# A change to a kernel

A Trainium2 kernel in Tile. Each change is traced through the code before it is run; then its result is given, and at the end why.

## The inputs

From the reference program:

~~~python
D_MODEL = 1024
BATCH = 1
SEQ = 512
DEPTH = 1
D_MIX = 2 * D_MODEL
D_ML = D_MIX // 2
N_ML_HEADS = 4
ML_HEAD_DIM = D_ML // N_ML_HEADS
QK_CONV = 4
ML_CHUNK = 128
D_CV = D_MIX - D_ML
CV_KERNEL = 31
N_IN = 2 * D_ML + D_ML + D_ML + 2 * N_ML_HEADS + 2 * D_CV
D_FF = ((8 * D_MODEL // 3 + 127) // 128) * 128
FFN_KERNEL = 3
N_MOD = 6
EPS = 1e-6
kernel_name = "hymba_style_mlstm_conformer_convffn_block"
_drawn_inputs = setup_inputs
def setup_inputs(seed: int = 0) -> dict:
    key = jax.random.key(seed)
    ks = jax.random.split(key, 24)
    def nrm(k, shape, scale):
        return jax.random.normal(k, shape, jnp.float32) * scale
    def gain(k, shape):
        return 1.0 + nrm(k, shape, 0.05)
    Ly = DEPTH
    fbias = jnp.linspace(3.0, 6.0, N_ML_HEADS, dtype=jnp.float32)[None, :] + nrm(ks[9], (Ly, N_ML_HEADS), 0.1)
    return {
        "x": nrm(ks[0], (BATCH, SEQ, D_MODEL), 1.0),
        "c": nrm(ks[1], (BATCH, D_MODEL), 1.0),
        "ada_w": nrm(ks[2], (Ly, D_MODEL, N_MOD * D_MODEL), 0.5 * D_MODEL ** -0.5),
        "ada_b": nrm(ks[3], (Ly, N_MOD * D_MODEL), 0.02),
        "mix_pre_g": gain(ks[4], (Ly, D_MODEL)),
        "mix_post_g": gain(ks[5], (Ly, D_MODEL)),
        "w_in": nrm(ks[6], (Ly, D_MODEL, N_IN), D_MODEL ** -0.5),
        "qk_conv_w": nrm(ks[7], (Ly, QK_CONV, 2 * D_ML), QK_CONV ** -0.5),
        "qk_conv_b": nrm(ks[8], (Ly, 2 * D_ML), 0.02),
        "igate_b": nrm(ks[10], (Ly, N_ML_HEADS), 0.1),
        "fgate_b": fbias,
        "ml_norm_g": gain(ks[11], (Ly, D_ML)),
        "cv_dw_w": nrm(ks[12], (Ly, CV_KERNEL, D_CV), CV_KERNEL ** -0.5),
        "cv_dw_b": nrm(ks[13], (Ly, D_CV), 0.02),
        "cv_ln_g": gain(ks[14], (Ly, D_CV)),
        "cv_ln_b": nrm(ks[15], (Ly, D_CV), 0.02),
        "w_out": nrm(ks[16], (Ly, D_MIX, D_MODEL), D_MIX ** -0.5),
        "ffn_pre_g": gain(ks[17], (Ly, D_MODEL)),
        "ffn_post_g": gain(ks[18], (Ly, D_MODEL)),
        "ffn_up": nrm(ks[19], (Ly, D_MODEL, 2 * D_FF), D_MODEL ** -0.5),
        "ffn_conv_w": nrm(ks[20], (Ly, FFN_KERNEL, 2 * D_FF), FFN_KERNEL ** -0.5),
        "ffn_conv_b": nrm(ks[21], (Ly, 2 * D_FF), 0.02),
        "ffn_down": nrm(ks[22], (Ly, D_FF, D_MODEL), D_FF ** -0.5),
    }
def setup_inputs(seed=0):
    import zlib
    import numpy as np
    out = dict(_drawn_inputs(seed))
    spreads = {}
    factors = {'mix_pre_g': 3.764,
     'mix_post_g': 3.507,
     'qk_conv_b': 64.0,
     'igate_b': 200.0,
     'ml_norm_g': 5.96,
     'cv_dw_b': 6.54,
     'cv_ln_g': 4.35,
     'cv_ln_b': 22.314,
     'ffn_pre_g': 3.004,
     'ffn_post_g': 3.99,
     'ffn_conv_b': 7.391}
    for name, (base, spread) in spreads.items():
        noise = np.random.default_rng([zlib.crc32(name.encode()), seed]).standard_normal(out[name].shape)
        drawn = base * np.exp(spread * noise) if base else spread * noise
        out[name] = __import__('jax').numpy.asarray(drawn.astype(out[name].dtype))
    for name, factor in factors.items():
        out[name] = (out[name] * factor).astype(out[name].dtype)
    return out
~~~

## The kernel

This version passes the check below. Parts that the changes do not touch are left out, as marked.

~~~python
from contextlib import ExitStack, contextmanager
import numpy as np
import concourse.bass as bass
import concourse.tile as tile
from concourse import mybir
from concourse._compat import with_exitstack
from concourse.masks import make_identity
F32 = mybir.dt.float32
F32R = mybir.dt.float32r
BF16 = mybir.dt.bfloat16
AF = mybir.ActivationFunctionType
ALU = mybir.AluOpType
PSUM = bass.MemoryType.PSUM
P = 128
D = 1024
T = 512
KT = D // P
NT = T // P
H = 4
DH = 256
DFF = 2816
NF = DFF // P
CK = 31
LATER = 100000
EPS = 1e-6
SLOTS = 44
ADAS = 2
SIDE = 5
WARM = (3, 8, 8, 2, 10)
CVS = 4
WSLOTS = 20
RAWS = 2
VEC = {}
# ... lines 34 to 41 left out
NVEC = _n
MIX = [*range(6), *range(8, 14), 6, 7, 14, 15]
@with_exitstack
def decoder_layer(ctx, tc, w_glu0, x, c, adaT, vecs, w_glu, w_qko, w_v0, w_v, w_out, w_up, w_down, out):
    nc = tc.nc
    V, S, G, PE = nc.vector, nc.scalar, nc.gpsimd, nc.tensor
    const = ctx.enter_context(tc.tile_pool(name="const", bufs=1))
    slots = ctx.enter_context(tc.tile_pool(name="slots", bufs=SLOTS))
    wpool = ctx.enter_context(tc.tile_pool(name="wpool", bufs=WSLOTS))
    raws = ctx.enter_context(tc.tile_pool(name="raws", bufs=RAWS))
    upool = ctx.enter_context(tc.tile_pool(name="upool", bufs=1))
    dram = ctx.enter_context(tc.tile_pool(name="dram", bufs=1, space=bass.MemoryType.DRAM))
    adas = ctx.enter_context(tc.tile_pool(name="adas", bufs=ADAS))
    small = ctx.enter_context(tc.tile_pool(name="small", bufs=6))
    psum = ctx.enter_context(tc.tile_pool(name="psum", bufs=1, space=PSUM))
    early_pool = tc.tile_pool(name="early", bufs=2)
    early_raws = early_pool.__enter__()
    @contextmanager
    def in_order():
        traced = nc.cur_bb.bb.instructions
        first = traced[-1]
        yield
        a = next(i for i in reversed(range(len(traced))) if traced[i] is first) + 1
        last = {}
        for ins in traced[a:]:
            if ins.engine in (V.engine, S.engine, G.engine):
                if ins.engine in last:
                    tc.add_manual_dep(ins, last[ins.engine].name, mybir.DependencyInfo(mybir.DependencyClass.NoSync, mybir.DependencyReason.DATA),
                                      reason="program order")
                last[ins.engine] = ins
    def slot(name, dt=F32):
        return slots.tile([P, T], dt, tag="t", name=name)
    def mmbank(name):
        return psum.tile([P, T], F32, tag="mm", bufs=4, name=name)
    def atbank(name):
        return psum.tile([P, T], F32, tag="at", bufs=2, name=name)
    cspool = tc.tile_pool(name="cspool", bufs=1, space=PSUM)
    cps = cspool.__enter__().tile([P, D], F32, name="cps")
    cvpool = []
    def cvbank(name):
        return cvpool[0].tile([P, T], F32, tag="cv", name=name)
    ident = const.tile([P, P], F32, name="ident")
    make_identity(nc, ident)
    ones = const.tile([P, P], F32, name="ones")
    V.memset(ones, 1.0)
    tri = const.tile([P, P], F32, name="tri")
    G.affine_select(out=tri, in_=ones, pattern=[[1, P]], compare_op=ALU.is_ge, fill=0.0, base=0, channel_multiplier=-1)
    cmask = const.tile([P, P], F32, name="cmask")
    V.memset(cmask, 0.0)
    G.affine_select(out=cmask, in_=cmask, pattern=[[1, P]], compare_op=ALU.is_ge, fill=1e30, base=0, channel_multiplier=-1)
    zero = const.tile([P, 1], F32, name="zero")
    V.memset(zero, 0.0)
    mhalf = const.tile([P, NT], F32, name="mhalf")
    V.memset(mhalf, -0.5)
    vec = const.tile([P, NVEC], F32, name="vec")
    cb = const.tile([P, D], F32, name="cb")
    crow = slots.tile([P, T], F32, tag="t", name="crow"), slots.tile([P, T], F32, tag="t", name="crow")
    for hf in range(2):
        nc.sync.dma_start(crow[hf][:1, :], c[hf * T : (hf + 1) * T].rearrange("(a n) -> a n", a=1))
    xn = [[slot(f"xn{tt}_{hf}") for hf in range(2)] for tt in range(NT)]
    def x_load(tts):
        for tt in tts:
            for hf in range(2):
                (nc.scalar if hf else nc.sync).dma_start(xn[tt][hf], x[tt * P : (tt + 1) * P, hf * T : (hf + 1) * T])
    x_load(range(2))
    FIRST = VEC["mix_pre_g"][1]
    def vcol(name, i):
        a = VEC[name][0] + i
        return vec[:, a : a + 1]
    def vcols(name, i, n):
        a = VEC[name][0] + i
        return vec[:, a : a + n]
    first_silu = const.tile([P, 1], F32, name="first_silu")
    S.activation(first_silu, zero, AF.Silu)
    for hf in range(2):
# ... lines 117 to 119 left out
    mod = const.tile([P, 48], F32, name="mod")
    spare = []
    cvw = const.tile([P, CK * KT], F32, name="cvw")
    ghalf = const.tile([P, KT], F32, name="ghalf")
    def ada_block(i, behind):
        if i % 6 < 4 and 24 <= i < 40:
            r = spare[0][:, 2 * (i % 6) : 2 * (i % 6) + 2, :].rearrange("p j t -> p (j t)")
        else:
            r = adas.tile([P, D], F32, tag="ada", name=f"ada_{i}")
        nc.scalar.dma_start(r, adaT[i // 2][:, (i % 2) * D : (i % 2 + 1) * D])
        junk = small.tile([P, D], BF16, tag="junk", bufs=1, name=f"junk_{i}")
        t = V.scalar_tensor_tensor(out=junk, in0=r, scalar=1.0, in1=cb, op0=ALU.mult, op1=ALU.mult, accum_out=mod[:, i : i + 1])
        tc.add_manual_dep(t.ins, behind.ins.name, mybir.DependencyInfo(mybir.DependencyClass.NoSync, mybir.DependencyReason.DATA),
                          reason="order on VectorE")
    def ada_done(a, b):
        V.tensor_tensor(out=mod[:, a:b], in0=mod[:, a:b], in1=vcols("ada_b", a, b - a), op=ALU.add)
    def w_split(src, name, pool=None, tag="w", eng=None):
        n = src.shape[1]
        pool = pool or wpool
        hi = pool.tile([P, T], F32R, tag=tag, name=f"{name}h")
        lo = pool.tile([P, T], F32R, tag=tag, name=f"{name}l")
        S.activation(hi[:, :n], src, AF.Copy)
        (eng or G).tensor_tensor(out=lo[:, :n], in0=src, in1=hi[:, :n].bitcast(F32), op=ALU.subtract)
        return hi, lo
    def w_load(view, name, pool=None, tag="w"):
        n = view.shape[1]
        r = raws.tile([P, 2048], F32, tag="raw", name=name)
        nc.sync.dma_start(r[:, :n], view)
        return [w_split(r[:, a : min(a + T, n)], f"{name}_{a}", pool, tag) for a in range(0, n, T)]
    def blk(pieces, b):
        hi, lo = pieces[b // 4]
        a = (b % 4) * P
        return hi[:, a : a + P], lo[:, a : a + P]
    def mm3(ps, a, b, start, stop, again=False):
        for i, (l, r) in enumerate(((a[0], b[0]), (a[0], b[1]), (a[1], b[0]))):
            PE.matmul(ps, l, r, start=start and i == 0, stop=stop and i == 2, skip_group_check=again)
    def colsum(acc, n, name):
        ps = atbank(name)
        for i in range(n // P):
            PE.matmul(ps[:, i : i + 1], acc[:, i * P : (i + 1) * P], ones[:, :1], start=True, stop=True)
        return ps
    def bcast(col, n, name, bank=atbank):
        ps = bank(name)
        for i in range(n // P):
            PE.matmul(ps[:, i * P : (i + 1) * P], col[:, i : i + 1].to_broadcast([P, P]), ident, start=True, stop=True)
        return ps
    def rms_bcast(ps, n, scale, name, bank=atbank):
        m = n // P
        t = small.tile([P, NT], F32, tag="rt", name=f"{name}_t")
        V.tensor_scalar(out=t[:, :m], in0=ps[:, :m], scalar1=scale, scalar2=EPS, op0=ALU.mult, op1=ALU.add)
        r = small.tile([P, NT], F32, tag="rr", name=f"{name}_r")
        G.tensor_tensor(out=r[:, :m], in0=t[:, :m], in1=mhalf[:, :m], op=ALU.pow)
        return bcast(r, n, f"{name}_b", bank)
    def rms_factor(acc, n, scale, name):
        return rms_bcast(colsum(acc, n, f"{name}_s"), n, scale, name)
    RD = float(D) ** 0.5
    first = []
    def first_load(k):
        r = (raws if k % 4 < 2 else early_raws).tile([P, 2048], F32, tag="raw", name=f"ada{k}")
        for i in range(2):
            nc.sync.dma_start(r[:, i * D : (i + 1) * D], adaT[k][:, i * D : (i + 1) * D])
        first.append(r)
    first_load(0)
    nc.sync.dma_start(vec[:, :FIRST], vecs[:, :FIRST])
    def turn_x(j, tt):
        PE.transpose(xT_ps[j][:, tt * P : (tt + 1) * P], xn[tt][j // NT][:, j % NT * P : (j % NT + 1) * P], ident)
    xT_ps = [mmbank(f"xT{j}") if j % 6 < 4 else atbank(f"xT{j}") for j in range(KT)]
    def x_scale(tt, xs):
        for hf in range(2):
            if hf or tt == NT - 1:
                S.activation(xn[tt][hf], xn[tt][hf], AF.Identity, scale=xs[:, 1:])
            else:
                V.tensor_scalar(out=xn[tt][hf], in0=xn[tt][hf], scalar1=xs[:, 1:], scalar2=None, op0=ALU.mult)
            for i in range(NT if hf == 0 else 2):
                turn_x(NT * hf + i, tt)
    def keep_busy(n, j=5):
        for _ in range(n):
            PE.transpose(xT_ps[j][:, 3 * P :], ident, ident)
# ... lines 198 to 202 left out
    for tt in range(NT):
        xsq = small.tile([P, 2], F32, tag="adap", name=f"xsq{tt}")
        V.scalar_tensor_tensor(out=xjunks[1], in0=xn[tt][1], scalar=1.0, in1=xn[tt][1], op0=ALU.mult, op1=ALU.mult, accum_out=xsq[:, 1:])
        S.activation(xjunks[0], xn[tt][0], AF.Square, accum_out=xsq[:, :1])
        xs = small.tile([P, 2], F32, tag="gsk", name=f"xs{tt}")
# ... lines 208 to 217 left out
    bp1 = const.tile([P, KT], F32, name="bp1")
    G.tensor_scalar(out=bp1, in0=vcols("ada_b", 0, 2 * KT).rearrange("p (j two) -> p j two", two=2)[:, :, 0], scalar1=1.0, scalar2=None,
                    op0=ALU.add)
    g32 = const.tile([P, KT], F32, name="g32")
    G.tensor_scalar(out=g32, in0=vcols("mix_pre_g", 0, KT), scalar1=RD, scalar2=None, op0=ALU.mult)
    xr = [slot(f"xr{j}") for j in range(KT)]
    for j in range(6, KT):
        for tt in range(NT):
# ... lines 226 to 228 left out
    def x_out(j, eng):
        if eng is S:
            S.activation(xr[j], xT_ps[j], AF.Copy)
        else:
            V.tensor_copy(xr[j], xT_ps[j])
    def u_tiles(name):
        hi = upool.tile([P, KT, T], F32R, tag="uh", name=f"{name}h")
        lo = upool.tile([P, KT, T], F32R, tag="ul", name=f"{name}l")
        return hi, lo, [(hi[:, j, :], lo[:, j, :]) for j in range(KT)]
    _, _, u = u_tiles("u")
    def make_u(j, src, n, gs, sh, rb, hi, lo, name):
        t = slots.tile([P, T], F32, tag="t", name=f"{name}t")[:, :n]
        V.scalar_tensor_tensor(out=t, in0=src, scalar=gs, in1=rb, op0=ALU.mult, op1=ALU.mult)
        S.activation(hi, t, AF.Identity, bias=sh)
        V.scalar_tensor_tensor(out=lo, in0=t, scalar=sh, in1=hi.bitcast(F32), op0=ALU.add, op1=ALU.subtract)
# ... lines 244 to 246 left out
    def glu_weights(i):
        glu_w[i] = w_load(w_glu[i], f"wglu{i}")
    banks0 = [mmbank(f"glu{i}") if i < 4 else atbank(f"glu{i}") for i in range(G0)]
    def part_sum(k, i):
        if i == 0:
            parts[k] = small.tile([P, 2], F32, tag="adap", name=f"adap{k}"), small.tile([P, 2], F32, tag="gsk", name=f"gsk{k}")
        part = parts[k][0]
        junk = small.tile([P, D], BF16, tag="junk", bufs=1, name=f"junk{k}_{i}")
        V.scalar_tensor_tensor(out=junk, in0=first[k][:, i * D : (i + 1) * D], scalar=1.0, in1=cps, op0=ALU.mult, op1=ALU.mult,
                               accum_out=part[:, i : i + 1])
    def part_gains(k):
        part, gsk = parts[k]
        V.tensor_scalar(out=gsk[:, :1], in0=part[:, :1], scalar1=bp1[:, k : k + 1], scalar2=g32[:, k : k + 1], op0=ALU.add, op1=ALU.mult)
        V.tensor_scalar(out=gsk[:, 1:], in0=part[:, 1:], scalar1=vcol("ada_b", 2 * k + 1), scalar2=None, op0=ALU.add)
    parts = {}
    rows0 = {}
    def w_rows(k):
        rows0[k] = adas.tile([P, D], F32, tag="ada", name=f"wglu0_{k}")
        nc.sync.dma_start(rows0[k][:, : G0 * P], w_glu0[k])
    def w_part(k, a, n):
        wk.append(w_split(rows0[k][:, a : a + n], f"wglu0_{k}_{a}"))
    def glu_pass(ps, i, p):
        a, b = ((0, 0), (1, 0), (0, 1))[p]
        PE.matmul(ps, blk(wk, i)[a], u[k][b], start=k == 0 and p == 0, stop=k == KT - 1 and p == 1)
    for k in range(KT):
# ... lines 272 to 281 left out
        hi, lo = u[k]
        if k == 0:
# ... lines 284 to 292 left out
            w_part(k, T, (G0 - 4) * P)
            V.tensor_scalar(out=xr[0], in0=xT_ps[0], scalar1=sc, scalar2=sh, op0=ALU.mult, op1=ALU.add)
            for j, eng in ((6, S), (4, V), (7, S), (5, S)):
                x_out(j, eng)
            G.tensor_tensor(out=lo, in0=xr[k], in1=hi.bitcast(F32), op=ALU.subtract)
            for i, p in ((0, 0), (1, 0), (0, 1), (2, 0), (1, 1), (3, 0), (2, 1), (4, 0), (3, 1), (5, 0), (4, 1), (5, 1)):
                glu_pass(banks0[i], i, p)
            for i, ps in enumerate(banks0):
                glu_pass(ps, i, 2)
        else:
            w_part(k, 0, T)
            w_part(k, T, (G0 - 4) * P)
# ... lines 305 to 307 left out
            sc, sh = parts[k][1][:, :1], parts[k][1][:, 1:]
            S.activation(hi, xr[k], AF.Identity, scale=sc, bias=sh)
            S.activation(xr[k], xr[k], AF.Identity, scale=sc, bias=sh)
            (V if k == KT - 1 else G).tensor_tensor(out=lo, in0=xr[k], in1=hi.bitcast(F32), op=ALU.subtract)
            if k < KT - 1:
                for p in range(3):
                    for i, ps in enumerate(banks0):
                        glu_pass(ps, i, p)
            else:
                for i, ps in enumerate(banks0):
                    glu_pass(ps, i, 0)
# ... lines 319 to 331 left out
    vpool = ctx.enter_context(tc.tile_pool(name="vpool", bufs=2))
    cvs = ctx.enter_context(tc.tile_pool(name="cvs", bufs=CVS))
    cvpool.append(ctx.enter_context(tc.tile_pool(name="cvpool", bufs=2, space=PSUM)))
    cvx = [None] * KT
    def glu_gate(i):
        t = slot(f"gt{i}")
        S.activation(t, glu_ps[i, 1], AF.Tanh, scale=0.5)
        V.scalar_tensor_tensor(out=t, in0=t, scalar=1.0, in1=glu_ps[i, 0], op0=ALU.add, op1=ALU.mult)
        cvx[i] = t
    def proj(ps, pieces, off):
        for k in range(KT):
            mm3(ps, blk(pieces, off + k), u[k], k == 0, k == KT - 1)
# ... lines 344 to 353 left out
    gz = const.tile([P, NT, 2 * H], F32, name="gz")
    GB = 2 * H
    def make_v(h):
        n = DH + (0 if h else GB)
        wv = []
        for q in range(0, KT, 4):
            r = raws.tile([P, 2048], F32, tag="raw", name=f"wv{h}_{q}")
            nc.sync.dma_start(r[:, : 4 * n], w_v[h - 1, q // 4] if h else w_v0[q // 4])
            if h:
                for i in range(2):
                    hi, lo = w_split(r[:, i * 2 * n : (i + 1) * 2 * n], f"wv{h}_{q + i}")
                    wv += [(hi[:, :n], lo[:, :n]), (hi[:, n:], lo[:, n:])]
            else:
                wv += [tuple(w[:, :n] for w in w_split(r[:, i * n : (i + 1) * n], f"wv{h}_{q + i}")) for i in range(4)]
        va = vpool.tile([P, 2 * T + 8], F32, tag="vh", name=f"v{h}").rearrange("p (c n) -> p c n", c=NT)
# ... lines 369 to 371 left out
        for tt, ps in enumerate(banks):
# ... lines 373 to 380 left out
    def conv4(ps, i, name):
        t = slot(f"{name}c")
        w = lambda tap: vcol("qk_conv_w", tap * 16 + i)
        S.activation(t, ps, AF.Identity, bias=vcol("qk_conv_b", i), scale=w(3))
        for d in range(1, 4):
            last_e[0] = V.scalar_tensor_tensor(out=t[:, d:], in0=ps[:, : T - d], scalar=w(3 - d), in1=t[:, d:], op0=ALU.mult, op1=ALU.add)
        S.activation(t, t, AF.Silu)
        return t
    hy = [None] * (2 * KT)
    heads = {}
    def head_load(h):
        pieces = []
        for part in range(3):
            pieces += w_load(w_qko[3 * h + part], f"wqko{h}_{part}")
        heads[h] = (pieces, [], [], [])
# ... lines 396 to 410 left out
    def attention(h):
        _, qs, ks, so = heads[h]
# ... lines 413 to 420 left out
        ssq = small.tile([P, NT], F32, tag="ssq", name=f"ssq{h}")
        dm = small.tile([P, NT], F32, tag="dm", name=f"dm{h}")
        hn = [slot(f"hn{h}_{i}") for i in range(2)]
        for tt in range(NT):
# ... lines 425 to 428 left out
            junk = small.tile([P, DH], BF16, tag="junk2", bufs=2, name=f"junko{h}_{tt}")
# ... lines 430 to 435 left out
        rd = small.tile([P, NT], F32, tag="rd", name=f"rd{h}")
        fac = small.tile([P, NT], F32, tag="fac", name=f"fac{h}")
# ... lines 438 to 443 left out
        for tt in range(NT):
# ... lines 445 to 459 left out
    for _ in make_v(0):
        pass
    def g16(name):
        return const.tile([P, NT, H], F32, name=name)
    fpre = gz[:, :, H : 2 * H]
    fa, fe, fu, fl, fr, lf = (g16(f"g_{i}") for i in ("fa", "fe", "fu", "fl", "fr", "lf"))
# ... lines 466 to 474 left out
    OFF = [0, 512, 896, 1152]
    NS = [T - cc * P for cc in range(NT)]
    PLACE = [(0, 0), (1, 0), (2, 0), (1, 384)]
    def head_tiles(name, dt, three=None):
        three = three or [slots.tile([P, T], dt, tag="t", name=f"{name}{i}") for i in range(3)]
        return [three[s][:, a : a + n] for (s, a), n in zip(PLACE, NS)]
    E = [None] * H
    LO = 32
    Mhl = const.tile([P, T], F32R, name="Mhl")
    G.memset(Mhl.bitcast(F32), 0.0)
    pick = const.tile([P, H], F32R, name="pick")
# ... lines 486 to 488 left out
    def make_E(h):
        mb = atbank(f"Mb{h}")
        PE.matmul(mb, pick[:, h : h + 1].to_broadcast([P, P]), Mhl, start=True, stop=True)
        md = slot(f"Md{h}")
        V.tensor_tensor(out=md.rearrange("p (t m) -> p t m", t=NT), in0=mb.rearrange("p (t m) -> p t m", t=NT),
                        in1=cmask[:, None, :].to_broadcast([P, NT, P]), op=ALU.add)
        E[h] = head_tiles(f"E{h}", F32)
        for cc in range(NT):
            b = ga[:, cc, h : h + 1]
            S.activation(E[h][cc][:, :P], md[:, cc * P : (cc + 1) * P], AF.Exp, bias=b, scale=-1.0)
            if cc < NT - 1:
                S.activation(E[h][cc][:, P:], mb[:, (cc + 1) * P :], AF.Exp, bias=b, scale=-1.0)
# ... lines 501 to 505 left out
    for d in range(NT):
        PE.matmul(fv[:, d:, :], ones if d else tri, lf[:, : NT - d, :], start=d == 0, stop=d == NT - 1)
    Fc, ga = g16("Fc"), g16("ga")
    V.tensor_copy(Fc, fv)
# ... lines 510 to 513 left out
    for tt in range(NT):
        PE.transpose(aps[:H, tt * P : (tt + 1) * P], ga[:, tt, :], ident)
    Mr = slot("Mr")[:H, :]
    V.tensor_tensor_scan(out=Mr, data0=aps[:H, :], data1=zero[:H, :].to_broadcast([H, T]), initial=0.0, op0=ALU.max, op1=ALU.max)
    S.activation(Mhl[:H, :], Mr, AF.Copy)
# ... lines 519 to 522 left out
    for tt in range(NT):
# ... lines 524 to 529 left out
    RD = float(D) ** 0.5
    gains = const.tile([P, 4 * KT], F32, name="gains")
    rows_d = [dram.tile([D], F32, tag=f"row{i}", name=f"row_d{i}") for i in range(4)]
    def send_rows(a, n, queue=nc.scalar):
        ps = mmbank(f"gT{a}") if a == KT else atbank(f"gT{a}")
        PE.transpose(ps[:n, :P], gains[:, a : a + n], ident)
        t = slot(f"gTs{a}")[:, :P]
        V.tensor_copy(t[:n, :], ps[:n, :P])
        for i in range(n // KT):
            queue.dma_start(rows_d[a // KT + i].rearrange("(j p) -> j p", p=P), t[i * KT : (i + 1) * KT, :])
    def row(i, make, name, queue=nc.scalar):
        rows = make(name) if make is not cvtile else [make(f"{name}r{hf}") for hf in range(2)]
        for hf, r in enumerate(rows):
            queue.dma_start(r, rows_d[i][hf * T : (hf + 1) * T].partition_broadcast(P))
        return rows
    def gain(i, first, g):
        V.scalar_tensor_tensor(out=gains[:, i * KT : (i + 1) * KT], in0=mod[:, first : first + KT], scalar=RD, in1=vcols(g, 0, KT),
                               op0=ALU.mult, op1=ALU.mult)
    x1_d = [[dram.tile([P, T], F32, tag=f"x1d{tt}_{hf}", name=f"x1d{tt}_{hf}") for hf in range(2)] for tt in range(NT)]
    def cvtile(name):
        return cvs.tile([P, T], F32, tag="cvs", name=name)
    def sq_sum(src, col, name):
        junk = small.tile([P, T], BF16, tag="junk", bufs=1, name=f"{name}junk")
        S.activation(junk, src, AF.Square, accum_out=col)
    last_factor = [None]
    def token_factor(sq, name):
        t = small.tile([P, 1], F32, tag="tt", name=f"{name}t")
        last_factor[0] = V.tensor_scalar(out=t, in0=sq[:, :1], scalar1=sq[:, 1:2], scalar2=D * EPS, op0=ALU.add, op1=ALU.add)
        r = small.tile([P, 1], F32, tag="tr", name=f"{name}r")
        G.tensor_tensor(out=r, in0=t, in1=mhalf[:, :1], op=ALU.pow)
        return r
    def tok(tt):
        return slice(tt * P, (tt + 1) * P)
    KA = 8
    sc2 = mod[:, 24:40].rearrange("p (j two) -> p j two", two=2)
    msq = const.tile([P, 2 * NT], F32, name="msq")
    def wo_rows(hf, g):
        return w_load(w_out[hf, g], f"wo{hf}_{g}")
    mixa = [mmbank(f"mixa{tt}") for tt in range(NT)]
    def mix_first(n):
        if n % 4 == 0:
            wo[0] = wo_rows(0, n // 4)
        k = MIX[n]
        for tt, ps in enumerate(mixa):
            mm3(ps, (hy[k][0][:, tok(tt)], hy[k][1][:, tok(tt)]), wo[0][n % 4], n == 0, n == 2 * KT - 1)
    ys = [None] * KT
    ysum = const.tile([P, T], F32, name="ysum")
    ysq = const.tile([P, T], F32, name="ysq")
    def behind(ins, anchor):
        tc.add_manual_dep(ins.ins, anchor.ins.name, mybir.DependencyInfo(mybir.DependencyClass.NoSync, mybir.DependencyReason.DATA),
                          reason="order on an engine")
    def conv_tile(j, every=CK):
# ... lines 582 to 585 left out
        for d in range(1, SIDE + 1):
            t = cvs.tile([P, T], F32, tag="cvs", name=f"cs{j}_{d}")
# ... lines 588 to 614 left out
    FREE = 5
    tc.cur_priority += LATER
    for j in range(FREE):
        for _ in conv_tile(j):
            pass
    tc.cur_priority -= LATER
    def taps():
        for j in range(FREE, KT):
            yield from conv_tile(j, 5)
            yield
    paced = taps()
    def pace():
        tc.cur_priority += LATER
        next(paced, None)
        tc.cur_priority -= LATER
    def norm_mean():
        tot = cvbank("ytot")
        PE.matmul(tot, ones, ysum, start=True, stop=True)
        dm = cvtile("ydm")
        V.scalar_tensor_tensor(out=dm, in0=tot, scalar=-1.0 / P, in1=ysum, op0=ALU.mult, op1=ALU.add)
        S.activation(dm, dm, AF.Square, scale=KT**-0.5)
        V.tensor_tensor(out=ysq, in0=ysq, in1=dm, op=ALU.add)
        for j in range(KT):
            V.scalar_tensor_tensor(out=ys[j], in0=tot, scalar=-1.0 / D, in1=ys[j], op0=ALU.mult, op1=ALU.add)
    yr = []
    def norm_sums():
        yr.append(colsum(ysq, T, "ry_s"))
    def norm_rows():
        yb = rms_bcast(yr[0], T, 1.0 / D, "ry", cvbank)
        for j in range(KT):
            V.tensor_tensor(out=ys[j], in0=ys[j], in1=yb, op=ALU.mult)
            S.activation(ys[j], ys[j], AF.Silu, bias=vcol("cv_ln_b", j), scale=vcol("cv_ln_g", j))
            hi, lo = slot(f"yh{j}", F32R), slot(f"yl{j}", F32R)
            S.activation(hi, ys[j], AF.Copy)
            V.tensor_tensor(out=lo, in0=ys[j], in1=hi.bitcast(F32), op=ALU.subtract)
            hy[KT + j] = (hi, lo)
    for h in range(H - 1):
# ... lines 652 to 684 left out
        if h < H - 2:
            turns = steps
        else:
            for _ in steps:
                pass
# ... lines 690 to 718 left out
    for _ in steps:
        pass
    spare.append(upool.tile([P, KT, T], F32, tag="ul", name="spare"))
# ... lines 722 to 724 left out
    for n in range(10, 2 * KT):
        mix_first(n)
        if n == 10:
            send_rows(0, KT)
    mg = [slot(f"mg{tt}") for tt in range(NT)]
    x1 = [[slot(f"x1_{tt}_{hf}") for hf in range(2)] for tt in range(NT)]
    wide1 = vpool.tile([P, 2 * T + 8], F32, tag="vh", name="g1r")
    g1r = row(0, lambda n: [wide1[:, :T], wide1[:, T : 2 * T]], "g1")
    for tt in range(NT):
        for hf in range(2):
            nc.scalar.dma_start(x1[tt][hf], x[tok(tt), hf * T : (hf + 1) * T])
    for tt, ps in enumerate(mixa):
        V.tensor_tensor(out=mg[tt], in0=ps, in1=g1r[0], op=ALU.mult)
        sq_sum(ps, msq[:, 2 * tt : 2 * tt + 1], f"mixa{tt}")
    banks = [atbank(f"mixb{tt}") if tt < 2 else cvbank(f"mixb{tt}") for tt in range(NT)]
    for n_, k in enumerate(MIX[:KA]):
        if n_ % 4 == 0:
            wo = wo_rows(1, n_ // 4)
        for tt, ps in enumerate(banks):
# ... lines 744 to 748 left out
    HT = T // 2
    u2h = upool.tile([P, 2, KT, HT], F32R, tag="uh", name="u2h")
    u2l = upool.tile([P, 2, KT, HT], F32R, tag="ul", name="u2l")
    uns = {}
    def chain_sums(tt):
        ps = banks[tt]
        sq_sum(ps, msq[:, 2 * tt + 1 : 2 * tt + 2], f"mixb{tt}")
        un = adas.tile([P, D], F32, tag="ada", name=f"un{tt}")
        uns[tt] = [un[:, :T], un[:, T:]]
        V.tensor_tensor(out=uns[tt][1], in0=ps, in1=g1r[1], op=ALU.mult)
        return token_factor(msq[:, 2 * tt : 2 * tt + 2], f"rm{tt}")
    def chain_x(tt, r):
        xsq = small.tile([P, 2], F32, tag="xsq", name=f"xsq{tt}")
        for hf, m in enumerate((mg[tt], uns[tt][1])):
            V.scalar_tensor_tensor(out=x1[tt][hf], in0=m, scalar=r, in1=x1[tt][hf], op0=ALU.mult, op1=ALU.add)
            sq_sum(x1[tt][hf], xsq[:, hf : hf + 1], f"x1_{tt}_{hf}")
        for hf, un in enumerate(uns[tt]):
            V.tensor_tensor(out=un, in0=x1[tt][hf], in1=gs2r[hf], op=ALU.mult)
        return token_factor(xsq, f"rf{tt}")
    def chain_u(tt, r):
        for hf, un in enumerate(uns[tt]):
            V.scalar_tensor_tensor(out=un, in0=un, scalar=r, in1=sh2r[hf], op0=ALU.mult, op1=ALU.add)
    turned = {}
    def turn_tile(tt):
        turned[tt] = [atbank(f"xT{tt}_{hf}") for hf in range(2)]
        for tp, un in zip(turned[tt], uns[tt]):
            for i in range(NT):
                PE.transpose(tp[:, i * P : (i + 1) * P], un[:, i * P : (i + 1) * P], ident)
    def turn_out(tt):
        for hf, tp in enumerate(turned[tt]):
            js = slice(NT * hf, NT * (hf + 1))
            part = tp.rearrange("p (j t) -> p j t", j=NT)
            hi, lo = (z[:, tt // 2, js, (tt % 2) * P : (tt % 2 + 1) * P] for z in (u2h, u2l))
            S.activation(hi, part, AF.Copy)
            last_lo[0] = V.tensor_tensor(out=lo, in0=part, in1=hi.bitcast(F32), op=ALU.subtract)
    def mix_last(tt, a, b):
        for n_, k in enumerate(MIX[KA:]):
            if a <= n_ < b:
                mm3(banks[tt], (hy[k][0][:, tok(tt)], hy[k][1][:, tok(tt)]), wo[n_], False, n_ == 2 * KT - KA - 1)
    def raw_up(i):
        r = raws.tile([P, 2048], F32, tag="raw", name=f"wup{i}")
        nc.sync.dma_start(r, w_up[i])
        up_w[i] = []
        return r
    def up_split(i, r, pool, tag):
        q = len(up_w[i])
        up_w[i].append(w_split(r[:, q * T : (q + 1) * T], f"wup{i}_{q * T}", pool, tag, V))
    NE = 3
    early = []
    def up_half(th, i, only=None):
        for half, ps in enumerate(early[i]):
            if only not in (None, half):
                continue
            for k in range(KT):
                mm3(ps[:, th * HT : (th + 1) * HT], blk(up_w[i], half * KT + k), (u2h[:, th, k, :], u2l[:, th, k, :]), k == 0, k == KT - 1)
# ... lines 804 to 810 left out
    with in_order():
        for tt in range(3):
# ... lines 813 to 840 left out
        up_split(2, raw2, wpool, "w")
        early.append([cvbank(f"up2_{half}") for half in range(2)])
        up_half(0, 2, 0)
        turn_tile(3)
# ... lines 845 to 850 left out
    for tt in range(NT):
        for hf in range(2):
            nc.scalar.dma_start(x1_d[tt][hf], x1[tt][hf])
    def halves(z):
        return z.rearrange("p (h t) -> p h t", h=2)
    def conv3(ps, i, name):
        t = cvtile(f"{name}c")
        w = lambda tap: vcol("ffn_conv_w", tap * 44 + i)
        S.activation(t, ps, AF.Identity, bias=vcol("ffn_conv_b", i), scale=w(2))
        for d in range(1, 3):
            V.scalar_tensor_tensor(out=t[:, d:], in0=ps[:, : T - d], scalar=w(2 - d), in1=t[:, d:], op0=ALU.mult, op1=ALU.add)
        return t
    JP = NF // 2
    GJ = 4
    AT = [3, 5, 6, 7, 9, 10, 11, 13, 14, 15, 17]
    spill = {q: dram.tile([P, JP * T], F32, tag=f"spill{q}", name=f"spill{q}") for q in ("t1", "t2", "t3", "t4", "s34", "a22")}
    sums = {}
    def weight_load(j):
        sums[j] = [slot(f"b{j}_{q}") for q in range(4)]
        for q, t in enumerate(sums[j]):
            behind(nc.scalar.dma_start(t, w_down[j][:, q * T : (q + 1) * T]), anchor[0])
    def weight_sums(j):
        b11, b12, b21, b22 = sums[j]
        V.tensor_tensor(out=b11, in0=b12, in1=b11, op=ALU.subtract)
        G.tensor_tensor(out=b12, in0=b22, in1=b12, op=ALU.subtract)
        V.tensor_tensor(out=b22, in0=b22, in1=b11, op=ALU.subtract)
        G.tensor_tensor(out=b21, in0=b21, in1=b22, op=ALU.subtract)
    def weight_store(j):
        for q, t in zip(("t1", "t3", "t4", "t2"), sums.pop(j)):
            behind(nc.scalar.dma_start(spill[q][:, j * T : (j + 1) * T], t), anchor[0])
    af, asum = [], []
    anchor = [None]
    def split_f(src, name, wide):
        if wide:
            hl = vpool.tile([P, 2 * T + 8], F32R, tag="vh", name=name)
            hi, lo = hl[:, :T], hl[:, T : 2 * T]
        else:
            hi, lo = slot(f"{name}h", F32R), slot(f"{name}l", F32R)
        S.activation(hi, src, AF.Copy)
        V.tensor_tensor(out=lo, in0=src, in1=hi.bitcast(F32), op=ALU.subtract)
        return hi, lo
    for i in range(NF):
        if i < NE:
            pa, pg = early[i]
        else:
            pieces = w_load(w_up[i], f"wup{i}")
            if i in AT:
                weight_load(AT.index(i))
            if i in (4, 8, 12, 16):
                ada_block(38 + i // 2, last_lo[0])
# ... lines 901 to 903 left out
                gain(3, 40, "ffn_post_g")
            if i == 20:
                send_rows(3 * KT, KT)
                wide = adas.tile([P, D], F32, tag="ada", name="g2r")
                g2r = row(3, lambda n: [wide[:, :T], wide[:, T:]], "g2")
            both = []
            for half in range(2):
                ps = mmbank(f"up{i}_{half}")
                for k in range(KT):
                    mm3(halves(ps), blk(pieces, half * KT + k), (u2h[:, :, k, :], u2l[:, :, k, :]), k == 0, k == KT - 1)
                both.append(ps)
            pa, pg = both
        a = conv3(pa, i, f"fa{i}")
        g = conv3(pg, NF + i, f"fg{i}")
        anchor[0] = S.activation(g, g, AF.Silu)
        if i % 2 == 0:
            x_, r_ = slot(f"fx{i}"), slot(f"fr{i}")
        cs = slice(i % 2 * HT, (i % 2 + 1) * HT)
        V.tensor_tensor(out=x_[:, cs], in0=a[:, :HT], in1=g[:, :HT], op=ALU.mult)
        V.tensor_tensor(out=r_[:, cs], in0=a[:, HT:], in1=g[:, HT:], op=ALU.mult)
        if i % 2:
            y_, q_ = slot(f"fy{i}"), slot(f"fq{i}")
            G.tensor_tensor(out=y_[:, :HT], in0=r_[:, :HT], in1=r_[:, HT:], op=ALU.add)
            G.tensor_tensor(out=y_[:, HT:], in0=y_[:, :HT], in1=x_[:, :HT], op=ALU.subtract)
            G.tensor_tensor(out=q_[:, :HT], in0=x_[:, :HT], in1=r_[:, :HT], op=ALU.subtract)
            G.tensor_tensor(out=q_[:, HT:], in0=x_[:, HT:], in1=y_[:, HT:], op=ALU.subtract)
            af.append(split_f(x_, f"fx{i}", i == 1))
            asum.append(split_f(y_, f"fy{i}", i == 1))
            j = i // 2
            nc.scalar.dma_start(spill["s34"][:, j * T : (j + 1) * T], q_)
            nc.scalar.dma_start(spill["a22"][:, j * HT : (j + 1) * HT], r_[:, HT:])
        if i - 1 in AT:
            weight_store(AT.index(i - 1))
        if i in AT:
            weight_sums(AT.index(i))
    fsq = const.tile([P, 2 * NT], F32, name="fsq")
    banks = [[None, None] for _ in range(NT)]
    for tt, hf, make in [(2, 1, atbank), (3, 1, atbank), (0, 0, cvbank), (1, 0, cvbank), (0, 1, mmbank), (1, 1, mmbank), (2, 0, mmbank), (3, 0, mmbank)]:
        banks[tt][hf] = make(f"dn{tt}_{hf}")
    turn, at = [0], [0]
    ring = [upool.tile([P, KT, T], F32, tag=tag, name=f"ring{tag}").rearrange("p j t -> p (j t)") for tag in ("uh", "ul")]
    rings = [z[:, a : a + 2048] for a in (0, 2048) for z in ring]
    def product(weights, left, th, hf, name, js=range(JP), start=False, by_tile=JP):
        late = []
        for a in range(js.start, js.stop, GJ):
            m = min(GJ, js.stop - a)
            r = rings[at[0] % len(rings)] if at[0] > 1 else raws.tile([P, 2048], F32, tag="raw", name=f"{name}_{a}")
            at[0] += 1
            nc.sync.dma_start(r[:, : m * T].rearrange("p (j n) -> p j n", j=m), weights(a, a + m))
            for n in range(m):
                j = a + n
                turn[0] += 1
                w = w_split(r[:, n * T : (n + 1) * T], f"{name}_{j}", eng=V if turn[0] % 2 else G)
                if j < by_tile:
                    for q in range(2):
                        piece(left(j), q, w, banks[2 * th + q][hf], start and j == 0, j == js.stop - 1)
                else:
                    late.append((j, w))
        return late
    def piece(left, q, w, ps, start, stop):
        hi, lo, off = left
        ts = slice(off + q * P, off + (q + 1) * P)
        mm3(ps, (hi[:, ts], lo[:, ts]), w, start, stop, True)
    def plain(q):
        return lambda a, b: w_down[a:b, :, q * T : (q + 1) * T].rearrange("j p n -> p j n")
    def summed(q):
        return lambda a, b: spill[q][:, a * T : b * T].rearrange("p (j n) -> p j n", j=b - a)
    def keep(th, hf, name, make=cvtile):
        out = [make(f"{name}{q}") for q in range(2)]
        for q, t in enumerate(out):
            S.activation(t, banks[2 * th + q][hf], AF.Copy)
        return out
    def put(kept, th, hf):
        for q, t in enumerate(kept):
            ps = banks[2 * th + q][hf]
            V.tensor_tensor(out=ps, in0=ps, in1=t, op=ALU.add)
    def back(q, a, n, name):
        t = slot(f"{name}r")
        nc.scalar.dma_start(t[:, :n], spill[q][:, a : a + n])
        hi, lo = slot(f"{name}h", F32R), slot(f"{name}l", F32R)
        S.activation(hi[:, :n], t[:, :n], AF.Copy)
        G.tensor_tensor(out=lo[:, :n], in0=t[:, :n], in1=hi[:, :n].bitcast(F32), op=ALU.subtract)
        return hi, lo
    def back_a22(a):
        return back("a22", a * HT, min(T, (JP - a) * HT), f"a22_{a}")
    product(plain(0), lambda j: (*af[j], 0), 1, 1, "p1", start=True)
    p1 = keep(1, 1, "kp1")
    product(plain(2), lambda j: (*af[j], HT), 0, 0, "p2", start=True)
    put(p1, 0, 0)
    product(summed("t2"), lambda j: (*asum[j], HT), 1, 1, "p6")
    u2 = keep(1, 1, "ku2")
    s34 = [back("s34", j * T, T, f"s34_{j}") for j in range(JP)]
    product(summed("t1"), lambda j: (*asum[j], 0), 0, 1, "p5", start=True)
    p5 = keep(0, 1, "kp5")
    a22 = [back_a22(0)]
    product(summed("t3"), lambda j: (*s34[j], 0), 1, 1, "p7")
    u3 = keep(1, 1, "ku3", slot)
    put(p5, 1, 1)
    t4 = summed("t4")
    product(t4, lambda j: (*a22[0], 0), 1, 0, "p4a", range(1), start=True)
    put(u3, 1, 0)
    a22 += [back_a22(a) for a in range(2, JP, 2)]
    product(plain(3), lambda j: (*s34[j], HT), 0, 1, "p3")
    put(u2, 0, 1)
    res, xr = {}, {}
    def x1_load(tt):
        for hf in range(2):
            xr[tt, hf] = cvtile(f"xr{tt}_{hf}")
            nc.sync.dma_start(xr[tt, hf], x1_d[tt][hf])
    def square(tt, hf):
        sq_sum(banks[tt][hf], fsq[:, 2 * tt + hf : 2 * tt + hf + 1], f"dn{tt}_{hf}")
    def scaled(tt, hf):
        res[tt, hf] = slot(f"fo{tt}_{hf}")
        return V.tensor_tensor(out=res[tt, hf], in0=banks[tt][hf], in1=g2r[hf], op=ALU.mult)
    def finish(tt, r):
        for hf in (1, 0):
            z = res[tt, hf]
            V.scalar_tensor_tensor(out=z, in0=z, scalar=r, in1=xr[tt, hf], op0=ALU.mult, op1=ALU.add)
            nc.sync.dma_start(out[tok(tt), hf * T : (hf + 1) * T], z)
    def a22_left(j):
        return *a22[j // 2], j % 2 * HT
    late = product(t4, a22_left, 1, 0, "p4", range(1, JP), by_tile=JP - 4)
    for tt in range(2):
        x1_load(tt)
        for hf in range(2):
            square(tt, hf)
            scaled(tt, hf)
        finish(tt, token_factor(fsq[:, 2 * tt : 2 * tt + 2], f"ro{tt}"))
    for tt in range(2, NT):
        x1_load(tt)
        square(tt, 1)
        scaled(tt, 1)
    for tt in range(2, NT):
        for j, w in late:
            piece(a22_left(j), tt - 2, w, banks[tt][0], False, j == JP - 1)
        square(tt, 0)
        r = token_factor(fsq[:, 2 * tt : 2 * tt + 2], f"ro{tt}")
        behind(scaled(tt, 0), last_factor[0])
        finish(tt, r)
def _layout(i):
    f = lambda n: np.asarray(i[n])
    c_ = np.ascontiguousarray
    w_in = f("w_in")[0]
    def cols(w, n0):
        return w[:, n0 : n0 + P].reshape(-1, P, P).transpose(1, 0, 2)
    def tiles(w, starts, per):
        blocks = [cols(w, s).reshape(P, -1) for s in starts]
        return c_(np.stack([np.concatenate(blocks[a : a + per], 1) for a in range(0, len(blocks), per)]))
    vec = lambda v: v.reshape(-1, P).T
    taps = lambda w: np.concatenate([vec(r) for r in w], 1)
    gate_b = np.concatenate([f("igate_b")[0], f("fgate_b")[0]])
    ada_order = [b * KT + j for j in range(KT) for b in (1, 0)] + [2 * KT + j for j in range(KT)]
    ada_order += [b * KT + j for j in range(KT) for b in (4, 3)] + [5 * KT + j for j in range(KT)]
    adaT = f("ada_w")[0].T.reshape(48, P, D)[ada_order]
    vecs = {
        "ada_b": vec(f("ada_b")[0])[:, ada_order],
        "gate_b": np.broadcast_to(np.tile(gate_b, NT), (P, NT * 2 * H)),
        "qk_conv_w": taps(f("qk_conv_w")[0]), "cv_dw_w": taps(f("cv_dw_w")[0]), "ffn_conv_w": taps(f("ffn_conv_w")[0]),
    }
    vw = lambda w: c_(w.reshape(2, 4, P, -1).transpose(0, 2, 1, 3).reshape(2, P, -1))
    parts = [vecs[n] if n in vecs else vec(f(n)[0]) for n in VEC]
    qko = [(base + h * DH + e * P) for h in range(H) for base in (0, D, 3 * D) for e in range(2)]
    a0 = 4 * D + 2 * H
# ... lines 1067 to 1081 left out
def kernel(**inputs):
# ... lines 1083 to 1086 left out
    for name, a in _layout(inputs).items():
        arrays[f"in_{name}"] = a
        args.append(nc.dram_tensor(f"in_{name}", a.shape, mybir.dt.from_np(a.dtype), kind="ExternalInput").ap())
    out = nc.dram_tensor("out", (T, D), F32, kind="ExternalOutput").ap()
# ... lines 1091 to 1097 left out
~~~

## The check

Each version is built for the chip and then run in the instruction-level simulator with its race detector on. The run must end, and the outputs must be finite and agree with the reference within bounds. A version can fail by a data race, a semaphore race, a deadlock, NaN or inf, wrong values, a read of memory that it has not written, or a refusal by the build. The simulator fills memory that was never written with NaN and refuses most reads of bytes that still belong to an earlier tile. Tile gives a tile its slot at its first write; tiles of one tag take their slots in the order in which the code first writes them, while other ready work may be reordered; a deadlock over slots is found when the kernel is built. The race detector takes semaphore waits and drains, with what follows from them, as order. Queue order serves between TensorE's matmuls and transposes, except in the row-tile case below; on another engine it does not order a compute instruction's write after an earlier compute instruction's read, whatever the distance. It also counts as data races, when nothing orders them, two engines on one PSUM bank and 32-partition quadrant, reads included; two matmuls from different row tiles of one tiling mode into one bank and quadrant; and two Pool instructions in which different Q7 cores both read or both write the same 16 partitions, the cores being counted from each operand's start partition. A wait on an engine's compute instruction covers its earlier compute instructions. Most reads of SBUF or PSUM bytes last written under another tensor's name are refused, padding included.

## Change 1, to the kernel above

~~~diff
--- before.py
+++ after.py
@@ -23,7 +23,8 @@
 CK = 31
 LATER = 100000
 EPS = 1e-6
-SLOTS = 44
+SLOTS = 36
+SIDES = 8
 ADAS = 2
 SIDE = 5
 WARM = (3, 8, 8, 2, 10)
@@ -47,6 +48,7 @@
     V, S, G, PE = nc.vector, nc.scalar, nc.gpsimd, nc.tensor
     const = ctx.enter_context(tc.tile_pool(name="const", bufs=1))
     slots = ctx.enter_context(tc.tile_pool(name="slots", bufs=SLOTS))
+    sides = ctx.enter_context(tc.tile_pool(name="sides", bufs=SIDES))
     wpool = ctx.enter_context(tc.tile_pool(name="wpool", bufs=WSLOTS))
     raws = ctx.enter_context(tc.tile_pool(name="raws", bufs=RAWS))
     upool = ctx.enter_context(tc.tile_pool(name="upool", bufs=1))
@@ -71,6 +73,8 @@
                 last[ins.engine] = ins
     def slot(name, dt=F32):
         return slots.tile([P, T], dt, tag="t", name=name)
+    def side_tile(name):
+        return sides.tile([P, T], F32, tag="sd", name=name)
     def mmbank(name):
         return psum.tile([P, T], F32, tag="mm", bufs=4, name=name)
     def atbank(name):
@@ -334,7 +338,7 @@
     cvpool.append(ctx.enter_context(tc.tile_pool(name="cvpool", bufs=2, space=PSUM)))
     cvx = [None] * KT
     def glu_gate(i):
-        t = slot(f"gt{i}")
+        t = side_tile(f"gt{i}")
         S.activation(t, glu_ps[i, 1], AF.Tanh, scale=0.5)
         V.scalar_tensor_tensor(out=t, in0=t, scalar=1.0, in1=glu_ps[i, 0], op0=ALU.add, op1=ALU.mult)
         cvx[i] = t
@@ -727,7 +731,7 @@
         if n == 10:
             send_rows(0, KT)
     mg = [slot(f"mg{tt}") for tt in range(NT)]
-    x1 = [[slot(f"x1_{tt}_{hf}") for hf in range(2)] for tt in range(NT)]
+    x1 = [[side_tile(f"x1_{tt}_{hf}") for hf in range(2)] for tt in range(NT)]
     wide1 = vpool.tile([P, 2 * T + 8], F32, tag="vh", name="g1r")
     g1r = row(0, lambda n: [wide1[:, :T], wide1[:, T : 2 * T]], "g1")
     for tt in range(NT):
@@ -862,11 +866,11 @@
         return t
     JP = NF // 2
     GJ = 4
-    AT = [3, 5, 6, 7, 9, 10, 11, 13, 14, 15, 17]
+    AT = [3, 4, 5, 7, 8, 9, 11, 12, 13, 15, 16]
     spill = {q: dram.tile([P, JP * T], F32, tag=f"spill{q}", name=f"spill{q}") for q in ("t1", "t2", "t3", "t4", "s34", "a22")}
     sums = {}
     def weight_load(j):
-        sums[j] = [slot(f"b{j}_{q}") for q in range(4)]
+        sums[j] = [side_tile(f"b{j}_{q}") for q in range(4)]
         for q, t in enumerate(sums[j]):
             behind(nc.scalar.dma_start(t, w_down[j][:, q * T : (q + 1) * T]), anchor[0])
     def weight_sums(j):
@@ -880,8 +884,10 @@
             behind(nc.scalar.dma_start(spill[q][:, j * T : (j + 1) * T], t), anchor[0])
     af, asum = [], []
     anchor = [None]
-    def split_f(src, name, wide):
-        if wide:
+    def split_f(src, name, wide, home=None):
+        if home is not None:
+            hi, lo = home
+        elif wide:
             hl = vpool.tile([P, 2 * T + 8], F32R, tag="vh", name=name)
             hi, lo = hl[:, :T], hl[:, T : 2 * T]
         else:
@@ -917,18 +923,24 @@
         g = conv3(pg, NF + i, f"fg{i}")
         anchor[0] = S.activation(g, g, AF.Silu)
         if i % 2 == 0:
-            x_, r_ = slot(f"fx{i}"), slot(f"fr{i}")
+            make = side_tile if i > AT[-1] + 1 else slot
+            x_, r_ = make(f"fx{i}"), make(f"fr{i}")
         cs = slice(i % 2 * HT, (i % 2 + 1) * HT)
         V.tensor_tensor(out=x_[:, cs], in0=a[:, :HT], in1=g[:, :HT], op=ALU.mult)
         V.tensor_tensor(out=r_[:, cs], in0=a[:, HT:], in1=g[:, HT:], op=ALU.mult)
         if i % 2:
-            y_, q_ = slot(f"fy{i}"), slot(f"fq{i}")
+            y_, q_ = make(f"fy{i}"), make(f"fq{i}")
             G.tensor_tensor(out=y_[:, :HT], in0=r_[:, :HT], in1=r_[:, HT:], op=ALU.add)
             G.tensor_tensor(out=y_[:, HT:], in0=y_[:, :HT], in1=x_[:, :HT], op=ALU.subtract)
             G.tensor_tensor(out=q_[:, :HT], in0=x_[:, :HT], in1=r_[:, :HT], op=ALU.subtract)
             G.tensor_tensor(out=q_[:, HT:], in0=x_[:, HT:], in1=y_[:, HT:], op=ALU.subtract)
-            af.append(split_f(x_, f"fx{i}", i == 1))
-            asum.append(split_f(y_, f"fy{i}", i == 1))
+            home = [None, None]
+            if i == NF - 1:
+                ring = [upool.tile([P, KT, T], F32, tag=tag, name=f"ring{tag}").rearrange("p j t -> p (j t)") for tag in ("uh", "ul")]
+                ends = [ring[1][:, 2048 + n * T : 2048 + (n + 1) * T].bitcast(F32R) for n in range(4)]
+                home = [ends[:2], ends[2:]]
+            af.append(split_f(x_, f"fx{i}", i == 1, home[0]))
+            asum.append(split_f(y_, f"fy{i}", i == 1, home[1]))
             j = i // 2
             nc.scalar.dma_start(spill["s34"][:, j * T : (j + 1) * T], q_)
             nc.scalar.dma_start(spill["a22"][:, j * HT : (j + 1) * HT], r_[:, HT:])
@@ -941,13 +953,13 @@
     for tt, hf, make in [(2, 1, atbank), (3, 1, atbank), (0, 0, cvbank), (1, 0, cvbank), (0, 1, mmbank), (1, 1, mmbank), (2, 0, mmbank), (3, 0, mmbank)]:
         banks[tt][hf] = make(f"dn{tt}_{hf}")
     turn, at = [0], [0]
-    ring = [upool.tile([P, KT, T], F32, tag=tag, name=f"ring{tag}").rearrange("p j t -> p (j t)") for tag in ("uh", "ul")]
-    rings = [z[:, a : a + 2048] for a in (0, 2048) for z in ring]
+    rings = [ring[0][:, :2048], ring[1][:, :2048], ring[0][:, 2048:]]
     def product(weights, left, th, hf, name, js=range(JP), start=False, by_tile=JP):
         late = []
         for a in range(js.start, js.stop, GJ):
             m = min(GJ, js.stop - a)
-            r = rings[at[0] % len(rings)] if at[0] > 1 else raws.tile([P, 2048], F32, tag="raw", name=f"{name}_{a}")
+            turn_at = at[0] % (RAWS + len(rings))
+            r = raws.tile([P, 2048], F32, tag="raw", name=f"{name}_{a}") if turn_at < RAWS else rings[turn_at - RAWS]
             at[0] += 1
             nc.sync.dma_start(r[:, : m * T].rearrange("p (j n) -> p j n", j=m), weights(a, a + m))
             for n in range(m):
@@ -978,7 +990,7 @@
             ps = banks[2 * th + q][hf]
             V.tensor_tensor(out=ps, in0=ps, in1=t, op=ALU.add)
     def back(q, a, n, name):
-        t = slot(f"{name}r")
+        t = side_tile(f"{name}r")
         nc.scalar.dma_start(t[:, :n], spill[q][:, a : a + n])
         hi, lo = slot(f"{name}h", F32R), slot(f"{name}l", F32R)
         S.activation(hi[:, :n], t[:, :n], AF.Copy)
@@ -1008,7 +1020,7 @@
     res, xr = {}, {}
     def x1_load(tt):
         for hf in range(2):
-            xr[tt, hf] = cvtile(f"xr{tt}_{hf}")
+            xr[tt, hf] = side_tile(f"xr{tt}_{hf}")
             nc.sync.dma_start(xr[tt, hf], x1_d[tt][hf])
     def square(tt, hf):
         sq_sum(banks[tt][hf], fsq[:, 2 * tt + hf : 2 * tt + hf + 1], f"dn{tt}_{hf}")
@@ -1022,15 +1034,17 @@
             nc.sync.dma_start(out[tok(tt), hf * T : (hf + 1) * T], z)
     def a22_left(j):
         return *a22[j // 2], j % 2 * HT
-    late = product(t4, a22_left, 1, 0, "p4", range(1, JP), by_tile=JP - 4)
     for tt in range(2):
         x1_load(tt)
+    late = product(t4, a22_left, 1, 0, "p4", range(1, JP), by_tile=JP - 4)
+    for tt in range(2, NT):
+        x1_load(tt)
+    for tt in range(2):
         for hf in range(2):
             square(tt, hf)
             scaled(tt, hf)
         finish(tt, token_factor(fsq[:, 2 * tt : 2 * tt + 2], f"ro{tt}"))
     for tt in range(2, NT):
-        x1_load(tt)
         square(tt, 1)
         scaled(tt, 1)
     for tt in range(2, NT):
~~~

### Trace

1. The hunks in order.
 - Constants: `SLOTS` 44 to 36, new `SIDES = 8`.
 - Pool `sides`, tag `sd`, 8 tiles of [128, 512] fp32, with helper `side_tile`.
 - `glu_gate`: the eight `gt{i}` move to `sides`.
 - `x1`: eight tiles move to `sides`.
 - `AT` changes; `weight_load` takes four `sd` tiles per call.
 - `split_f` gets `home`.
 - `fx`, `fr`, `fy`, `fq` come from `sides` when the even `i` exceeds `AT[-1] + 1 = 17`.
 - At `i == 21`, `ring` is made and its last 2048 `ul` columns hold the final hi/lo pairs.
 - `rings` becomes three pieces, rotated with two `raws` tiles.
 - `back` stages in `sides`; `x1_load` uses `sides` and is issued earlier.

2. Space. 44 tiles of 2 KiB per partition become 36 + 8 = 44, so the total is unchanged. The `ring` tiles keep the tags and shapes they had; only their place in the code moves.

3. `sides` through the first half. `gt0` to `gt7` are eight tiles in eight buffers. The `x1` tiles then take the same eight, first written by `nc.scalar.dma_start(x1[tt][hf], ...)`, each after a gate tile's last reader. Readers of the gate tiles are in `conv_tile`, whose body is partly left out, and, as `ys`, in `norm_mean` and `norm_rows`. The printed drive of `conv_tile` (`for j in range(FREE)`, then `taps()`) precedes the mix, and nothing printed makes any of these readers depend on `x1`. No cycle shows here.

4. `sides` through the weight sums. At `i = 3`, j0 takes 4; at `i = 4`, j1 takes 4, and `weight_store(0)` follows at the foot of `i = 4` because `i - 1 = 3` is in `AT`. At `i = 5`, j2 needs j0's four, whose store is already earlier in the code and rests only on `anchor[0]`, the Silu of trip 4. Middle trip `i = 8`: j4 loads while j3 (from 7) is held, which makes 8. Last trips: j9 at 15, stored at 16; j10 at 16, stored at 17. `i = 18, 19` then use four tiles and `i = 20, 21` four. `AT` still has 11 entries, equal to `JP`. The `sd` count holds.

5. `make` at odd trips. At `i = 17` it is the one set at `i = 16`, where 16 > 17 is false, so `slot`. At `i = 19` it is `side_tile`, from `i = 18`. The later `for tt, hf, make in [...]` rebinds it only after the loop. Every name is bound before use.

6. Can the `slots` pool hold the FFN operands in 36? Every odd `i` appends two pairs: `af.append(split_f(x_, ...))` and `asum.append(split_f(y_, ...))`. For `i == 1` both are wide, in `vpool`. For `i == 21` both are in `ring`. The trips 3, 5, 7, 9, 11, 13, 15, 17, 19 are nine, each with `slot(f"{name}h", F32R), slot(f"{name}l", F32R)` twice: 9 × 4 = 36 slots. None is released before its products: `af` is read by p1 and p2, `asum` by p6 and p5, all after the loop.
 The peak at `i = 17` is 28 held, 4 for x, r, y, q, and 4 new halves: 36, which fits. Afterwards 32 stay. At `i = 19` four more halves make 36, with x, r, y, q in `sides`. The pool is exactly full.

7. Is a further `slots` tile written between trip 19 and the products? Yes: `if i == 20: send_rows(3 * KT, KT)`. Inside it, `t = slot(f"gTs{a}")[:, :P]`, then `V.tensor_copy(t[:n, :], ps[:n, :P])`. This is `gTs24`, tag `t`, in the untouched `send_rows`. Its first write follows trip 19's halves in code, so tag order puts it after the 36 tiles of step 6. It would be the 37th live tile of 36. Under 44 slots it fitted: 36 held plus `gTs24` plus `fx20` and `fr20` make 39.

8. Could the copy simply be put off until p1 and p2 release `af`? Its source is `ps = mmbank(...) if a == KT else atbank(...)`; with `a = 24`, it is an `at` bank, and `at` has `bufs=2`. `PE.transpose(ps[:n, :P], gains...)` writes it first, so `gT24` keeps one bank until the copy has read it.
 The next `at` tiles in the code are `dn2_1` and `dn3_1`, from `(2, 1, atbank), (3, 1, atbank)`. The first product is `product(plain(0), lambda j: (*af[j], 0), 1, 1, "p1", start=True)`, with `th = 1, hf = 1`, so `banks[2][1]` and `banks[3][1]`: both `at` banks. `dn2_1` can take the other bank; `dn3_1` can only take the one `gT24` holds.

9. The cycle in full: `gTs24` needs a slot; a slot needs an `af` or `asum` tile released; an `af` tile needs its p1 and p2 reads done; p1's `piece` for `q = 1` needs `dn3_1`; `dn3_1` needs `gT24` released; that release needs the copy into `gTs24`.
 Does `asum` offer a way out? p6 also accumulates into `banks[2]` and `banks[3]` with `hf = 1`, after `p1 = keep(1, 1, "kp1")`, and p5 alone does not release a tile that p6 also reads. Freeing any of the 36 passes through `dn3_1`. Reordering ready work does not open the ring, since none of these is ready.

10. Remaining places.
 - `ring[1][:, 2048:]` is 4 × 512 columns, ending at 4096 = 8 × 512; `rings` omits that piece, so product loads do not overwrite the final pairs. The `ul` tile first has to wait for `u2l`, last read by trip 21's matmuls, which precede the split.
 - `rings` rotation: indices 0 and 1 give `raws`, 2 to 4 the ring pieces; the shapes match.
 - `s34` wants 22 halves while `asum` holds 18 of 36; the last ones can wait for p5, which reads no `s34`.
 - The eight `xr` tiles match eight `sd` buffers after the `back` tiles are split.
 - Slot pressure inside `attention`, `head_proj` and `conv_tile` rests on left-out lines and is not judged.

11. Forecast: the printed lines give a closed wait over `slots` and `at` at trip 20, met on every schedule. It is a slot deadlock found when the kernel is built, before any simulated value exists. No other fault was found in the printed changes.

Verdict before the run: it deadlocks (chance of passing: 3 in 100).

### Result

The version deadlocked.

~~~text
DeadlockException: Deadlock detected!
Tile gTs24_6329 (needed by I-6330, InstTensorCopy from kernel.py::541) is waiting for a slot of tag 't' of pool 'slots' (bufs=36); all of that tag's slots are held by fx11h_5505, fx11l_5506, fx13h_5717, fx13l_5718, fx15h_5913, fx15l_5914, fx17h_6117, fx17l_6118, fx19h_6299, fx19l_6300, fx3h_4689, fx3l_4690, fx5h_4901, fx5l_4902, fx7h_5097, fx7l_5098, fx9h_5309, fx9l_5310, fy11h_5509, fy11l_5510, fy13h_5721, fy13l_5722, fy15h_5917, fy15l_5918, fy17h_6121, fy17l_6122, fy19h_6303, fy19l_6304, fy3h_4693, fy3l_4694, fy5h_4905, fy5l_4906, fy7h_5101, fy7l_5102, fy9h_5313, fy9l_5314.
Tile dn3_1_6493 (needed by I-6509, InstMatmult from kernel.py::159) is waiting for a slot of tag 'at' of pool 'psum' (bufs=2); all of that tag's slots are held by dn2_1_6492, gT24_6327.
Tile p1_10h_6605 (needed by I-6607, InstActivation from kernel.py::145) is waiting for a slot of tag 'w' of pool 'wpool' (bufs=20); all of that tag's slots are held by p1_0h_6502, p1_0l_6503, p1_1h_6512, p1_1l_6513, p1_2h_6522, p1_2l_6523, p1_3h_6532, p1_3l_6533, p1_4h_6544, p1_4l_6545, p1_5h_6554, p1_5l_6555, p1_6h_6564, p1_6l_6565, p1_7h_6574, p1_7l_6575, p1_8h_6585, p1_8l_6586, p1_9h_6595, p1_9l_6596.
Tile s34_8r_6901 (needed by I-6902, InstDMACopy from kernel.py::994) is waiting for a slot of tag 'sd' of pool 'sides' (bufs=8); all of that tag's slots are held by s34_0r_6853, s34_1r_6859, s34_2r_6865, s34_3r_6871, s34_4r_6877, s34_5r_6883, s34_6r_6889, s34_7r_6895.
If the tiles on a line above must be live at the same time, raise bufs= for their tag or give some of them another tag.
  line 1105, in kernel: with tile.TileContext(nc, schedule_with_timeline_sim=True) as tc:
~~~

## Trying a fix

Steps 6 to 9 found this fault: the message's `gTs24` waits on the 36 `slots` halves, and `dn3_1` on `gT24`, which waits for that copy. The repair must give `gTs24` a buffer outside `slots`; `sides` has room at trip 20, and the other `send_rows` calls keep theirs.

~~~diff
--- before.py
+++ after.py
@@ -535,8 +535,8 @@
     gains = const.tile([P, 4 * KT], F32, name="gains")
     rows_d = [dram.tile([D], F32, tag=f"row{i}", name=f"row_d{i}") for i in range(4)]
-    def send_rows(a, n, queue=nc.scalar):
+    def send_rows(a, n, queue=nc.scalar, make=slot):
         ps = mmbank(f"gT{a}") if a == KT else atbank(f"gT{a}")
         PE.transpose(ps[:n, :P], gains[:, a : a + n], ident)
-        t = slot(f"gTs{a}")[:, :P]
+        t = make(f"gTs{a}")[:, :P]
         V.tensor_copy(t[:n, :], ps[:n, :P])
         for i in range(n // KT):
@@ -910,5 +910,5 @@
                 gain(3, 40, "ffn_post_g")
             if i == 20:
-                send_rows(3 * KT, KT)
+                send_rows(3 * KT, KT, make=side_tile)
                 wide = adas.tile([P, D], F32, tag="ada", name="g2r")
                 g2r = row(3, lambda n: [wide[:, :T], wide[:, T:]], "g2")
~~~

The copy out of `gT24` no longer needs one of the 36, so `dn3_1` gets its bank. In `sides`, four tiles of trips 18 and 19, `gTs24` and four of trips 20 and 21 make nine over eight buffers, but the early ones go after their splits and stores. The other waits look like consequences. Later, 22 `s34` halves, 12 `a22` halves and two `ku3` tiles fill 36 exactly; this unreached stretch is the main risk. The space total is unchanged. Chance of passing: 86 in 100.

The patched version was refused by the build.

~~~text
DOES NOT COMPILE: [INTERNAL_ERROR] [NCC_INLA001] Unhandled exception with message: === BIR verification failed ===
Reason: Instruction output is consumed by FP32r matmult I-6609 but is not rounded to FP32r
Instruction: I-6619
Opcode: DMACopy
Instruction Source: (DMACopy: I-6619)Source Kernel "kernel:"File "kernel.py",line 964
Output index: 0
Argument AP:
Access Pattern: [[4096,128],[512,4],[1,512]]
Offset: 0
Memory Location: {ringul_6484}@SB<0,182176>(128x16384)#Internal DebugInfo: <ringul_6484||[128, 8, 512]>
[cut]
~~~

### A second try, on top of the first

The first fault is gone: slots are settled before the build reaches this verification, so another fault that it hid now shows. The message, cut at the end, names DMA I-6619 into `ringul` at offset 0, four blocks of 512: `ring[1][:, :2048]`, a raw fp32 weight load. FP32r matmul I-6609 consumes that memory location. The only FP32r data there are trip 21's halves in `ends`, at columns 2048 to 4095. The column ranges are disjoint, so the refusal evidently goes by the tile. Change 1 set it off by putting `ends` and a load piece into one `ul` tile. A repair can keep raw loads out of the halves' tile. Giving them the `ul` tile as F32R, and loads only the `uh` tile, needs no space.

~~~diff
--- before.py
+++ after.py
@@ -937,7 +937,7 @@
             home = [None, None]
             if i == NF - 1:
-                ring = [upool.tile([P, KT, T], F32, tag=tag, name=f"ring{tag}").rearrange("p j t -> p (j t)") for tag in ("uh", "ul")]
-                ends = [ring[1][:, 2048 + n * T : 2048 + (n + 1) * T].bitcast(F32R) for n in range(4)]
-                home = [ends[:2], ends[2:]]
+                ring = upool.tile([P, KT, T], F32, tag="uh", name="ringuh").rearrange("p j t -> p (j t)")
+                ends = upool.tile([P, KT, T], F32R, tag="ul", name="ends")
+                home = [(ends[:, 0, :], ends[:, 1, :]), (ends[:, 2, :], ends[:, 3, :])]
             af.append(split_f(x_, f"fx{i}", i == 1, home[0]))
             asum.append(split_f(y_, f"fy{i}", i == 1, home[1]))
@@ -954,5 +954,5 @@
         banks[tt][hf] = make(f"dn{tt}_{hf}")
     turn, at = [0], [0]
-    rings = [ring[0][:, :2048], ring[1][:, :2048], ring[0][:, 2048:]]
+    rings = [ring[:, :2048], ring[:, 2048:]]
     def product(weights, left, th, hf, name, js=range(JP), start=False, by_tile=JP):
         late = []
~~~

Every write into `ends` is now a split's F32R output, and every load goes to `raws` or `ringuh`, which only the splits read. The rotation becomes two `raws` tiles and two pieces, indices 0 to 3; `RAWS + len(rings)` follows by itself. Each reuse waits for splits earlier in the code, so no cycle is expected. Space is unchanged. What remains is that no values or races of this version have yet been simulated, the later `sides` reuse included. Chance of passing: 88 in 100.

The patched version passed the check.

The run confirms that both refusals are gone and that values and races pass in the simulator; the patched version was not run on a chip. The patch cures both faults for the check. Product rotation falls from five buffers to four. "must give `gTs24` a buffer outside `slots`" is false: moving trip 19's halves out would also free one. "every load goes to `raws` or `ringuh`" is true only of `product`: `back` loads into `sides`.

## Why change 1 failed

The deciding rule, as the first message states it: a tile waits until a slot of its tag is free. `send_rows` also stands in the kernel before the change; there 44 slots left room beside the 36 halves.

The second fault has another rule, from the build's refusal: data that an FP32r matmul consumes must be rounded to FP32r where a load like this one, from `w_down`, writes it. The refused load wrote other columns than the matmul's, so the test evidently covers the whole tile. Before the change the last halves were F32R tiles of `slots`, and both `ring` tiles held only raw weights. The patched version separates them again: `ends` is an F32R tile that only the splits write.

On a chip. The build stops while the instructions are being ordered, so no program exists and nothing reaches a chip.

The trace in hindsight. Steps 6 to 9 decided the result, and they hold.

Step 4 is false in "rests only on `anchor[0]`": `weight_store(0)` also reads what `weight_sums(0)` wrote on VectorE and Pool in trip 3. The count of `sides` tiles there is unaffected.

Step 10 checked that the loads into `ring[1]` miss the last pairs' columns, which is true but not enough: the raw loads and the FP32r halves shared one tile, and the build refuses that. Step 11's "No other fault was found" passed over it.

Step 3 and the last item of step 10 rested on left-out lines. The patched version has the same `sides` use for gates and `x1` and the same 36 slots, and it passes, so those doubts close for it.

To carry over. When a change cuts a pool's `bufs`, count the tiles held at the peak, then look for small helper tiles of the same tag, such as one inside an untouched function, and ask what PSUM bank their source holds meanwhile. When a tile is put to a second use, check its other writes too: FP32r operands and raw fp32 loads such as those from `w_down` need separate tiles.
